# A change to a kernel

A Trainium2 kernel in raw Bass. Each change is traced through the code before it is run; then its result is given, and at the end why.

## The inputs

From the reference program:

~~~python
D_MODEL = 1024
BATCH = 1
SEQ = 256
DEPTH = 1
HEAD_DIM = 64
ROPE_THETA = 500000.0
LN_EPS = 1e-5
NSA_HEADS = 8
NSA_KV_HEADS = 2
CMP_LEN = 32
CMP_STRIDE = 16
CMP_HIDDEN = 128
SEL_BLOCK = 64
SEL_COUNT = 16
WINDOW = 512
NSA_Q_CHUNK = 64
FORCE_BONUS = 1e4
DSA_HEADS = 4
IDX_HEADS = 8
IDX_DIM = 32
DSA_TOPK_MAX = 256
DSA_Q_CHUNK = 128
MEM_HEADS = 4
MEM_LEN = 256
PEER_HEADS = 8
PEER_N_KEYS = 128
PEER_KEY_DIM = 256
PEER_TOPK = 16
PEER_CHUNK = 128
PEER_N_EXPERTS = PEER_N_KEYS * PEER_N_KEYS
DEEPNORM_ALPHA = (2.0 * DEPTH) ** 0.25
DEEPNORM_BETA = (8.0 * DEPTH) ** -0.25
IN_SPLITS = (
    NSA_HEADS * HEAD_DIM,
    6 * NSA_KV_HEADS * HEAD_DIM,
    3 * NSA_HEADS,
    DSA_HEADS * HEAD_DIM,
    2 * HEAD_DIM,
    IDX_HEADS * IDX_DIM,
    IDX_DIM,
    IDX_HEADS,
    MEM_HEADS * HEAD_DIM,
)
IN_WIDTH = sum(IN_SPLITS)
kernel_name = 'hybrid_nsa_dsa_mem_peer_deepnorm'
_drawn_inputs = setup_inputs
def setup_inputs(seed: int = 0) -> dict:
    key = jax.random.key(seed)
    ks = jax.random.split(key, 24)
    f32 = jnp.float32
    d = HEAD_DIM
    nrm = lambda k, shape, s: jax.random.normal(k, shape, f32) * s
    x = nrm(ks[0], (BATCH, SEQ, D_MODEL), 1.0)
    mem = nrm(ks[1], (BATCH, MEM_LEN, D_MODEL), 1.0)
    start = jax.random.randint(ks[2], (BATCH, 1), 0, 2048)
    positions = (start + jnp.arange(SEQ)[None, :]).astype(jnp.int32)
    half = PEER_KEY_DIM // 2
    return {
        'x': x,
        'mem': mem,
        'positions': positions,
        'w_in': nrm(ks[3], (DEPTH, D_MODEL, IN_WIDTH), D_MODEL ** -0.5),
        'nsa_pe_k': nrm(ks[4], (DEPTH, CMP_LEN, d), 0.1),
        'nsa_pe_v': nrm(ks[5], (DEPTH, CMP_LEN, d), 0.1),
        'nsa_cmp_w1_k': nrm(ks[6], (DEPTH, CMP_LEN * d, CMP_HIDDEN), (CMP_LEN * d) ** -0.5),
        'nsa_cmp_w2_k': nrm(ks[7], (DEPTH, CMP_HIDDEN, d), CMP_HIDDEN ** -0.5),
        'nsa_cmp_w1_v': nrm(ks[8], (DEPTH, CMP_LEN * d, CMP_HIDDEN), (CMP_LEN * d) ** -0.5),
        'nsa_cmp_w2_v': nrm(ks[9], (DEPTH, CMP_HIDDEN, d), CMP_HIDDEN ** -0.5),
        'w_mem_kv': nrm(ks[10], (DEPTH, D_MODEL, 2 * MEM_HEADS * d), D_MODEL ** -0.5),
        'w_out': nrm(ks[11], (DEPTH, D_MODEL, D_MODEL), D_MODEL ** -0.5 * DEEPNORM_BETA),
        'ln1_g': 1.0 + nrm(ks[12], (DEPTH, D_MODEL), 0.02),
        'ln1_b': nrm(ks[13], (DEPTH, D_MODEL), 0.02),
        'peer_w_query': nrm(ks[14], (DEPTH, D_MODEL, PEER_HEADS * PEER_KEY_DIM), D_MODEL ** -0.5),
        'peer_sub_keys_1': nrm(ks[15], (DEPTH, PEER_N_KEYS, half), half ** -0.5),
        'peer_sub_keys_2': nrm(ks[16], (DEPTH, PEER_N_KEYS, half), half ** -0.5),
        'peer_u': nrm(ks[17], (DEPTH, PEER_N_EXPERTS, D_MODEL), D_MODEL ** -0.5),
        'peer_v': nrm(ks[18], (DEPTH, PEER_N_EXPERTS, D_MODEL), DEEPNORM_BETA),
        'ln2_g': 1.0 + nrm(ks[19], (DEPTH, D_MODEL), 0.02),
        'ln2_b': nrm(ks[20], (DEPTH, D_MODEL), 0.02),
    }
def setup_inputs(seed=0):
    import zlib
    import numpy as np
    out = dict(_drawn_inputs(seed))
    spreads = {}
    factors = {'nsa_pe_k': 6.483, 'ln2_g': 2.842, 'ln2_b': 2.949}
    for name, (base, spread) in spreads.items():
        noise = np.random.default_rng([zlib.crc32(name.encode()), seed]).standard_normal(out[name].shape)
        drawn = base * np.exp(spread * noise) if base else spread * noise
        out[name] = jnp.asarray(drawn.astype(out[name].dtype))
    for name, factor in factors.items():
        out[name] = (out[name] * factor).astype(out[name].dtype)
    return out
~~~

## The kernel

This version passes the check below. Parts that the changes do not touch are left out, as marked.

~~~python
from contextlib import ExitStack
from itertools import chain
import numpy as np
import concourse.bass as bass
import concourse.mybir as mybir
F32 = mybir.dt.float32
F32R = mybir.dt.float32r
I32 = mybir.dt.int32
U32 = mybir.dt.uint32
ALU = mybir.AluOpType
ACT = mybir.ActivationFunctionType
AX_X = mybir.AxisListType.X
P = 128
D = 1024
S = 256
T = S // P
KD = D // P
HD = 64
SCALE = HD ** -0.5
# ... lines 20 to 26 left out
NK = 128
TK = 16
ALPHA = 2.0 ** 0.25
# ... lines 30 to 33 left out
PI_IN = 3.1415925
N0 = 41
NROUTE = 36
NTURN = 37
GN = S // 4
UR, UH = 5, 3
VR, VH = 8, 4
GB = 3
DVE_PAIR, ACT_PAIR = (0, 1), (2, 3)
POOL_FIRST = (2, 3)
# ... lines 44 to 49 stand in the diff
C_VC, C_VS, C_VW, C_VD, C_GATE, C_IW = 1504, 1632, 1760, 1888, 1952, 1976
C_ALL = 1984
N64 = 19
N32 = 9
CHUNKS = [(0, 512), (512, 512), (1024, 512), (1536, C_ALL - 1536)]
PROJ = [(0, 0), (1, 0), (0, 1), (0, 2), (0, 3), (1, 1), (1, 2), (1, 3)]
DONE = [5, 8]
NQ, KS, KW, DQ, KDD, IQ, IK, KC, VC = 0, 4, 5, 6, 8, 9, 11, 12, 14
SLOTS = 16
HK = TK // 2
# ... lines 60 to 73 left out
K_IOTA, K_ID, K_TRI, K_CB, K_FREQ = 0, 128, 256, 512, 512 + T * NC
K_ALL = K_FREQ + 12
def constants():
# ... lines 77 to 84 left out
    for at, half in ((0, 8), (8, 4)):
        c[:, K_FREQ + at:K_FREQ + at + half] = (500000.0 ** (-np.arange(half) / half)).astype(np.float32)
# ... lines 87 to 101 left out
A_RING = KD * D
# ... lines 103 to 126 left out
def peer_layer_kernel(nc, x, xT, memT, positions, w_tok, w_memq, w_memk, w_memv, w1k, w1v, w2k, w2v, peT,
                      w_out, ln1, wq, subk, uT, pv, ln2, consts, out):
    with ExitStack() as ctx:
        def sb(name, shape, dt=F32):
            return ctx.enter_context(nc.sbuf_tensor(name, shape, dt))
        def sem(name):
            return ctx.enter_context(nc.semaphore(name))
# ... lines 134 to 142 left out
        xs = sb("xs", [P, T, D])
# ... lines 144 to 152 left out
        lnst = sb("lnst", [P, T, 8])
        pos_i = sb("pos_i", [P, T], I32)
        ps = ctx.enter_context(nc.psum_tensor("ps", [P, 8, 512], F32))
        def ar(at, n):
            return arena[:, at:at + n]
# ... lines 158 to 190 left out
        w_t = ar(A_WIN, KD * C_ALL).rearrange("p (k n) -> p k n", k=KD)
# ... lines 192 to 198 left out
        w_mq = ar(A_WMQ, KD * 256).rearrange("p (k n) -> p k n", k=KD)
        w_o = ar(A_WOUT, KD * D).rearrange("p (k n) -> p k n", k=KD)
        ring = ar(A_RING, RING * 1024).rearrange("p (b n) -> p b n", b=RING)
        h = ar(A_H, T * C_ALL).rearrange("p (t n) -> p t n", t=T)
        mq = ar(A_MQ, 1536).rearrange("p (a b s) -> p a b s", a=3, b=2)
# ... lines 204 to 207 left out
        sc = [(rawf[:, 2048:4096] if t == 0 else ar(A_S1, 2048)).rearrange("p (b n) -> p b n", b=2 * PH)
# ... lines 209 to 215 left out
        rt = ar(A_RT, 960)
        flat = ar(A_RT, 960).rearrange("p (a l g b) -> p a l g b", a=2, l=LP, g=2)
        TT = ar(A_TT, SLOTS * S).rearrange("p (s t) -> p s t", s=SLOTS)
        xb = [ar(A_X, 512), ar(A_X + 512, 512), ar(A_X2, 512)]
        PT = ar(A_PT, 1024).rearrange("p (b n) -> p b n", b=2)
        rl = [ar(A_PT, 1024).rearrange("p (i a s) -> p i a s", i=4, a=2),
              ar(A_RING + 5 * 1024, 2048).rearrange("p (i a s) -> p i a s", i=4, a=2)]
        ocs = [oh[:, 1 - t, :, :, :].rearrange("p a b c -> p (a b c)") for t in range(T)]
        ghk = ar(A_CX, 32)
        ghv = ar(A_CX + 32, 256).rearrange("p (g j b) -> p g j b", g=2, j=4)
        vbd = ar(A_CX + 288, 512).rearrange("p (g j n) -> p g j n", g=2, j=4)
        pc = ar(A_CX + 800, 120).rearrange("p (h b) -> p h b", h=8)
        pcp = ar(A_CX + 920, 256).rearrange("p (h b) -> p h b", h=8)
        pcT = ar(A_CX + 1176, 512).rearrange("p (t g s) -> p t g s", t=T, g=2)
        score = xs[:, 1, 0:512].rearrange("p (t s) -> p t s", t=T)
        dbias = xs[:, 1, 512:1024].rearrange("p (t s) -> p t s", t=T)
        top8 = gcoef[:, 0:8]
        x1T = [ar(A_XT0, 1024).rearrange("p (k t) -> p k t", k=KD), ar(A_XT1, 1024).rearrange("p (k t) -> p k t", k=KD)]
        V = ar(A_V, 512).rearrange("p (t b k) -> p t b k", t=T, b=2 * PH)
        IX = ar(A_V + 512, 512).bitcast(U32).rearrange("p (t b k) -> p t b k", t=T, b=2 * PH)
        IF = ar(A_R, 256).rearrange("p (b k) -> p b k", b=2 * PH)
        cand = ar(A_R + 256, PH * NCAND).rearrange("p (h c) -> p h c", h=PH)
        cande = ar(A_R + 656, PH * NCAND).rearrange("p (h c) -> p h c", h=PH)
        tv = ar(A_R + 1056, 128).rearrange("p (h k) -> p h k", h=PH)
        ti = ar(A_R + 1184, 128).bitcast(U32).rearrange("p (h k) -> p h k", h=PH)
        tf = ar(A_R + 1312, 128).rearrange("p (h k) -> p h k", h=PH)
        gs = ar(A_R + 1440, 16)
        ex = ar(A_EX, 768).rearrange("p (t a s) -> p t a s", t=T, a=3)
        te = ar(A_EX + 768, 256).rearrange("p (t h k) -> p t h k", t=T, h=PH)
        eq = [ar(A_EQ, PH * HK * NLEAD), ar(A_EQ + PH * HK * NLEAD, PH * HK * NCAND)]
        assert A_END <= A_WMQ
        G = arena[:, :].rearrange("p (c t) -> p c t", c=NK)
        ln2_sb = ar(0, 2048).rearrange("p (a n) -> p a n", a=2)
# ... lines 249 to 254 stand in the diff
        l_first = [sem(f"l_first{k}") for k in range(KD // 2)]
        l_second = [sem(f"l_second{k}") for k in range(KD // 2)]
        l_w1, l_w2, l_wo, l_ln1 = sem("l_w1"), sem("l_w2"), sem("l_wo"), sem("l_ln1")
        l_ring = [sem(f"l_ring{b}") for b in range(RING)]
        l_sk, l_ln2 = sem("l_sk"), sem("l_ln2")
        warm_zero = sem("warm_zero")
        pe_proj, h_saved = sem("pe_proj"), sem("h_saved")
        x_hi, x_lo, wt_hi, wt_lo = sem("x_hi"), sem("x_lo"), sem("wt_hi"), sem("wt_lo")
        pe_memp, mem_saved = sem("pe_memp"), sem("mem_saved")
        dve_chain = sem("dve_chain")
# ... lines 265 to 281 left out
        pe_rT, rT_saved = sem("pe_rT"), sem("rT_saved")
        table_ready = sem("table_ready")
        pool_first, pool_hot = sem("pool_first"), sem("pool_hot")
        act_dist = sem("act_dist")
        act_lows, act_hot = sem("act_lows"), sem("act_hot")
        dve_hot, pe_g = sem("dve_hot"), sem("pe_g")
        low_saved = sem("low_saved")
        u_in = [sem(f"u_in{b}") for b in range(UR)]
        v_in = [sem(f"v_in{b}") for b in range(VR)]
        u_hi, u_lo, v_hi, v_lo = sem("u_hi"), sem("u_lo"), sem("v_hi"), sem("v_lo")
# ... lines 292 to 297 stand in the diff
        def sums(u):
            t, k, g, heads = UNITS[u]
            c = {"sel": 4 * g, "win": 8 + 4 * g, "dsa": 16, "mem": 20}[k]
            return [gden[:, t, c + j:c + j + 1] for j in heads]
        def last_of(t, k):
            return max(u for u in range(NU) if UNITS[u][0] == t and UNITS[u][1] == k)
        def nth(*event):
            return TURNS.index(event)
        def gate_banks(g):
            return slice(2 + 2 * (g % GB), 4 + 2 * (g % GB))
# ... lines 308 to 321 left out
        def _(sp):
            for k in range(0, KD, 2):
                sp.dma_start(xT_sb[:, k:k + 2, :], xT[:, k:k + 2, :]).then_inc(l_first[k // 2], 16)
                sp.dma_start(w_t[:, k:k + 2, 0:512], w_tok[:, k:k + 2, 0:512]).then_inc(l_first[k // 2], 16)
            for k in range(0, KD, 2):
                sp.dma_start(w_t[:, k:k + 2, 512:1024], w_tok[:, k:k + 2, 512:1024]).then_inc(l_second[k // 2], 16)
            for n, (c0, w) in list(enumerate(CHUNKS))[2:]:
                sp.dma_start(w_t[:, :, c0:c0 + w], w_tok[:, :, c0:c0 + w]).then_inc(l_w[n], 16)
            sp.dma_start(memT_sb, memT).then_inc(l_mT, 16)
            sp.wait_ge(pe_proj, T * len(CHUNKS) - 2)
            sp.dma_start(w_mk, w_memk).then_inc(l_wmk, 16)
            sp.dma_start(w_mv, w_memv).then_inc(l_wmv, 16)
            sp.wait_ge(pe_proj, T * len(CHUNKS) - 1)
            sp.dma_start(w1[:, 0], w1k).then_inc(l_w1, 16)
            sp.dma_start(w1[:, 1], w1v).then_inc(l_w1, 16)
            sp.wait_ge(pe_proj, T * len(CHUNKS))
            sp.dma_start(w_mq, w_memq).then_inc(l_wmq, 16)
            sp.dma_start(xs[:, 0, :], x[:, 0, :]).then_inc(l_x, 16)
            sp.dma_start(w_o, w_out).then_inc(l_wo, 16)
            def load_query(j):
                if j >= RING:
                    sp.wait_ge(pe_q, j - RING + 1)
                sp.dma_start(ring[:, j % RING, :], wq[j % (2 * PH)]).then_inc(l_ring[j % RING], 16)
            def load_u(c):
                if c >= UR:
                    sp.wait_ge(pe_h, c - UR + 1)
                sp.dma_start(u_raw(c), uT[c]).then_inc(u_in[c % UR], 16)
            for j in range(RING - 2):
                load_query(j)
            sp.wait_ge(pe_hid, 2)
            sp.dma_start(ln_sb, ln1.partition_broadcast(P)).then_inc(l_ln1, 16)
            sp.wait_ge(idx_read, 16)
            for j in range(RING - 2, RING):
                load_query(j)
            sp.wait_ge(neg_ready, last_of(1, "dsa") + 1)
            sp.dma_start(xs[:, 1, :], x[:, 1, :]).then_inc(l_x, 16)
            for j in range(RING, 22):
                load_query(j)
            sp.wait_ge(pe_mix, 2 * T)
            sp.wait_ge(x1_ready, 2)
# ... lines 362 to 365 left out
            sp.wait_ge(topped, 1)
# ... lines 367 to 369 left out
                load_query(j)
            for c in range(UR, NK):
                load_u(c)
            for c in range(NK):
                if c == 0:
                    sp.wait_ge(pe_g, GN)
                elif c == 2:
                    sp.wait_ge(pre_gated, GN)
                elif 4 <= c < VR:
                    sp.wait_ge(pe_h, (NK - 2, NK - 1, NK, NK - 4)[c - 4])
# ... lines 380 to 391 stand in the diff
            pool.dma_start(pos_i[:, :], positions).then_inc(l_pos, 16)
            pool.dma_start(pe_sb, peT).then_inc(l_pe, 16)
            pool.dma_start(w2k_sb, w2k).then_inc(l_w2, 16)
            pool.dma_start(w2v_sb, w2v).then_inc(l_w2, 16)
            pool.dma_start(subk_sb, subk).then_inc(l_sk, 16)
            def onehots(g):
                if g >= 2:
                    pool.wait_ge(pe_g, g - 1)
                for q in POOL_FIRST:
                    ins = nc.gpsimd.tensor_scalar(pair[:, g % 2, q, 1, :], iota, tbl[:, 4 * g + q, 0:1], None, ALU.is_equal)
                    if q == POOL_FIRST[-1]:
                        ins.then_inc(pool_first, 1)
                for q in [q for q in range(4) if q not in ACT_HOT[g % len(ACT_HOT)]]:
                    ins = nc.gpsimd.tensor_scalar(hot2[:, g % 2, q, :], iota, tbl[:, 4 * g + q, 1:2], None, ALU.is_equal)
                ins.then_inc(pool_hot, 1)
            pool.wait_ge(table_ready, 1)
            for g in range(GN):
# ... lines 409 to 414 stand in the diff
                return nc.tensor.matmul(o, lhsT, rhs, start=start, stop=stop, skip_group_check=True)
            def advance(work, n):
                for _ in range(n):
                    next(work, None)
            def project_first():
                for k in range(KD):
                    if k % 2 == 0:
                        pe.wait_ge(l_first[k // 2], 32)
                    for t in range(T):
                        last = mm(ps[:, 4 + t, :], xT_sb[:, k, t * P:(t + 1) * P], w_t[:, k, 0:512], k == 0, k == KD - 1)
                        if k == KD - 1:
                            last.then_inc(pe_proj, 1)
            def project(i0, i1):
                for i in range(i0, i1):
                    t, n = PROJ[i]
                    c0, w = CHUNKS[n]
# ... lines 431 to 437 left out
                    for k in range(KD):
# ... lines 439 to 441 left out
                        ts = slice(t * P, (t + 1) * P)
                        products = ((xT_hi[:, k, ts], w_hi[n][:, k, :]), (xT_lo[:, k, ts], w_hi[n][:, k, :]),
                                    (xT_hi[:, k, ts], w_lo[:, k, c0:c0 + w]))
# ... lines 445 to 479 left out
            def turn_tokens():
                pe.wait_ge(l_const, 16)
                pe.wait_ge(roped, 1)
                for s, (kind, c0) in enumerate(src):
                    a = h[:, 0, c0:c0 + P] if kind == "h" else dup[:, c0:c0 + P]
# ... lines 485 to 487 left out
            def turn_later(q):
# ... lines 489 to 492 left out
                for s, (kind, c0) in list(enumerate(src))[4 * q:4 * q + 4]:
                    a = h[:, 1, c0:c0 + P] if kind == "h" else dup[:, c0:c0 + P]
                    last = nc.tensor.transpose(ps[:, 3, (s % 4) * P:(s % 4 + 1) * P], a, ident)
                last.then_inc(pe_tr, 1)
            def index_scores():
                pe.wait_ge(tr_saved, 4)
                for i in range(IDX_H):
                    r = slice(32 * (i % 4), 32 * (i % 4) + 32)
# ... lines 501 to 503 left out
            def index_later(part):
# ... lines 505 to 508 left out
                for a in range(2):
                    for i in (2 * part, 2 * part + 1):
                        r = slice(32 * i, 32 * i + 32)
# ... lines 512 to 552 left out
            def scores(u0):
                jobs = []
                for u in (u0, u0 + 1):
# ... lines 556 to 569 left out
                    for i, j in enumerate(heads):
                        if k in ("sel", "win"):
                            r = slice(64 * g, 64 * g + 64)
                            ops = (TT[r, NQ + j, q0:q1], TT[r, KS if k == "sel" else KW, 0:w])
                        elif k == "dsa":
                            r = slice(64 * (j % 2), 64 * (j % 2) + 64)
                            ops = (TT[r, DQ + j // 2, q0:q1], TT[r, KDD, 0:w])
                        else:
                            r = slice(64 * (j % 2), 64 * (j % 2) + 64)
# ... lines 579 to 592 left out
            def outputs(u):
# ... lines 594 to 602 left out
                for i, j in enumerate(heads):
                    for b in range(nb):
# ... lines 605 to 614 left out
                        else:
                            c0 = (0 if k == "dsa" else S) + j * HD
                            o = ps[:, 7, c0:c0 + HD]
# ... lines 618 to 631 left out
            def mix(t):
# ... lines 633 to 638 left out
                for part in parts:
                    pe.wait_ge(pT_saved, nth("o", t, part) + 1)
                    for half in range(2):
                        for k in range(4 * part, 4 * part + 4):
                            first, final = (part, k % 4) == (parts[0], 0), (part, k % 4) == (parts[1], 3)
                            last = mm(ps[:, 4 * (1 - t) + half, :], oT[t][:, k * P:(k + 1) * P],
                                      w_o[:, k, half * 512:(half + 1) * 512], first, final)
# ... lines 646 to 648 left out
            def turn_x1(t):
# ... lines 650 to 653 left out
                for part in range(2):
                    for i in range(4):
                        last = nc.tensor.transpose(ps[:, 6 + part, i * P:(i + 1) * P],
                                                   xs[:, t, (4 * part + i) * P:(4 * part + i + 1) * P], ident)
# ... lines 658 to 801 left out
            def expert_in(c):
# ... lines 803 to 805 left out
                for k in range(KD):
                    ks = slice(k * P, (k + 1) * P)
# ... lines 808 to 818 left out
            def gates(g):
# ... lines 820 to 822 left out
                if g >= GB:
                    pe.wait_ge(pre_gated, g - GB + 1)
# ... lines 825 to 830 left out
            for c in range(NK):
                if c == NTURN:
                    turn_routes()
                for g in range(GN):
                    if GROUP_AT[g] == c:
                        gates(g)
                expert_in(c)
            def expert_out(c):
                pe.wait_ge(v_lo, c + 1)
                pe.wait_ge(a_lo, c + 1)
                vh, vl = hi[:, v_hi_slot(c), :], lo[:, v_slot(c), :]
                for t in range(T):
# ... lines 843 to 851 stand in the diff
                for c in range(NK - NT, NK):
                    pe.wait_ge(v_lo, c + 1)
                    pe.wait_ge(a_lo, c + 1)
                    vh, vl, at_ = hi[:, v_hi_slot(c), :], lo[:, v_slot(c), :], a_tail[:, c - NK + NT, :, t * P:(t + 1) * P]
                    for m, (part, v) in enumerate(((0, vh), (0, vl), (1, vh))):
                        for half in halves:
                            last = mm(ps[:, 4 + 2 * t + half, :], at_[:, part, :], v[:, half * 512:(half + 1) * 512],
                                      False, c == NK - 1 and m == 2)
                last.then_inc(pe_tail, 1)
        @block.scalar
        def _(act):
# ... lines 863 to 865 left out
            def save_projection(t, n):
                c0, w = CHUNKS[n]
                i = PROJ.index((t, n))
                act.wait_ge(pe_proj, i + 1)
                nc.scalar.copy(h[:, t, c0:c0 + w], ps[:, 4 + i % 2, 0:w]).then_inc(h_saved, 1)
                if n == len(CHUNKS) - 1:
                    nc.scalar.activation(gate[:, t, :, :].rearrange("p h b -> p (h b)"),
                                         ps[:, 4 + i % 2, C_GATE - 1536:C_GATE - 1536 + 24], ACT.Exp, scale=-1.0
# ... lines 874 to 902 left out
            def cmp_exp(t):
                act.wait_ge(cx_ready, t + 1)
                nc.scalar.activation(pc, pc, ACT.Exp, scale=SCALE).then_inc(cx_exp, 1)
# ... lines 906 to 909 left out
            def exps(u):
# ... lines 911 to 913 left out
                for i in range(len(heads)):
                    c = 4 * (u % 4) + i
                    o = xb[u % 3][:, i * w:(i + 1) * w]
                    ins = nc.scalar.activation(o, ps[:, u % 2, i * w:(i + 1) * w] if k == "mem" else o, ACT.Exp,
                                               bias=gneg[:, c:c + 1], scale=SCALE, accum_out=sums(u)[i])
# ... lines 919 to 929 left out
            def root(t):
                act.wait_ge(var1, t + 1)
                nc.scalar.activation(lnst[:, t, 4:5], mean1[:, t, 1:2], ACT.Sqrt, bias=lnst[:, t, 7:8]).then_inc(root1, 1)
# ... lines 933 to 952 left out
            def split_tokens(t):
                if t == 0:
                    for half in l_first:
                        act.wait_ge(half, 32)
                ts = slice(t * P, (t + 1) * P)
                nc.scalar.copy(xT_hi[:, :, ts], xT_sb[:, :, ts]).then_inc(x_hi, 1)
            def split_chunk(n):
                c0, w = CHUNKS[n]
                if n > 1:
                    act.wait_ge(l_w[n], 16)
                for k in range(0, KD, 2):
                    if n == 1:
                        act.wait_ge(l_second[k // 2], 16)
                    nc.scalar.copy(w_hi[n][:, k:k + 2, :], w_t[:, k:k + 2, c0:c0 + w]).then_inc(wt_hi, 1)
# ... lines 967 to 1049 left out
            root(0)
            save_x1_turn(0)
            for j in range(4 * PH):
                if j == 2:
                    root(1)
# ... lines 1055 to 1079 left out
            def pairs(g):
# ... lines 1081 to 1086 left out
                for o, code in hots:
                    nc.scalar.activation(o, iota, ACT.Abs, scale=-1.0, bias=code).then_inc(act_dist, 1)
                act.wait_ge(pool_first, g + 1)
                for q in ACT_PAIR:
                    nc.scalar.activation(pair[:, g % 2, q, 0, :], pair[:, g % 2, q, 1, :].bitcast(F32), ACT.Copy,
                                         scale=tbl[:, 4 * g + q, 2:3]).then_inc(act_lows, 1)
                for n, (o, code) in enumerate(hots):
                    act.wait_ge(act_dist, before + n + 1)
                    nc.scalar.activation(o, o.bitcast(F32), ACT.Relu, scale=-1.0, bias=1.0)
                for n, q in enumerate(ACT_PAIR):
                    act.wait_ge(act_lows, len(ACT_PAIR) * g + n + 1)
                    ins = nc.scalar.activation(pair[:, g % 2, q, 1, :], pair[:, g % 2, q, 1, :].bitcast(F32), ACT.Copy,
                                               scale=tbl[:, 4 * g + q, 3:4])
                ins.then_inc(act_hot, 1)
            def save_low(g):
                act.wait_ge(pe_g, g + 1)
                if g >= 2:
# ... lines 1104 to 1109 stand in the diff
                    act.wait_ge(pe_h, NK - 3 + c)
                else:
                    act.wait_ge(pe_y, c - VH + 1)
                nc.scalar.copy(hi[:, v_hi_slot(c), :], raw[:, v_slot(c), :]).then_inc(v_hi, 1)
            for c in range(NK):
                gelu(c)
                if c + UH == NROUTE - 1:
                    route_exp()
                if c == NTURN - 1:
                    save_routes()
                if c == NTURN:
                    pairs(0)
                for g in range(GN):
                    if GROUP_AT[g] == c + 1:
                        save_low(g)
                for g in range(1, GN):
                    if GROUP_AT[g] == c + 2:
                        pairs(g)
                if c + UH < NK:
# ... lines 1129 to 1134 stand in the diff
                    nc.scalar.activation(lnst[:, 0, 6:7], lnst[:, 0, 4:5], ACT.Sqrt)
# ... lines 1136 to 1141 stand in the diff
            count = [0]
            def did(ins):
                count[0] += 1
                ins.then_inc(dve_chain, 1)
            def settle():
                dve.wait_ge(dve_chain, count[0])
            v.memset(xb[0], 0.0).then_inc(warm_zero, 1)
            dve.wait_ge(l_const, 16)
            dve.wait_ge(l_pos, 16)
            did(v.tensor_copy(posf, pos_i[:, :]))
            settle()
            for t in range(T):
                did(v.tensor_scalar(ang[:, t, :], kc[:, K_FREQ:K_FREQ + 12], posf[:, t:t + 1], None, ALU.mult))
            settle()
            did(v.tensor_scalar(turns, ang, 1.0 / (2 * np.pi), MAGIC, ALU.mult, ALU.add))
            settle()
            did(v.tensor_scalar(turns, turns, -MAGIC, None, ALU.add))
            settle()
            for part in TWO_PI:
                did(v.scalar_tensor_tensor(out=ang, in0=turns, scalar=-part, in1=ang, op0=ALU.mult, op1=ALU.add))
# ... lines 1162 to 1165 left out
            did(v.tensor_scalar(ang, ang, float(np.float32(np.pi / 2)), None, ALU.add))
            settle()
            did(v.scalar_tensor_tensor(out=ang, in0=sinv, scalar=float(np.float32(-2 * np.pi)), in1=ang,
                                       op0=ALU.mult, op1=ALU.add))
# ... lines 1170 to 1172 left out
            v.tensor_scalar(turns, turns, 0.0, None, ALU.add).then_inc(ang_ready, 1)
# ... lines 1174 to 1177 left out
            did(v.memset(lnst[:, :, 7:8], EPS))
            settle()
            v.memset(ghk, 0.0).then_inc(pad_zero, 1)
            def rest_tokens(t):
                dve.wait_ge(x_hi, t + 1)
                ts = slice(t * P, (t + 1) * P)
                v.tensor_tensor(xT_lo[:, :, ts], xT_sb[:, :, ts], xT_hi[:, :, ts].bitcast(F32), ALU.subtract).then_inc(x_lo, 1)
            def rest_chunk(n):
                c0, w = CHUNKS[n]
                for k in range(0, KD, 2):
                    dve.wait_ge(wt_hi, 4 * (n - 1) + k // 2 + 1)
                    v.tensor_tensor(w_lo[:, k:k + 2, c0:c0 + w], w_t[:, k:k + 2, c0:c0 + w],
                                    w_hi[n][:, k:k + 2, :].bitcast(F32), ALU.subtract).then_inc(wt_lo, 1)
# ... lines 1191 to 1194 left out
            def rope(t):
                dve.wait_ge(h_saved, DONE[t])
                jobs = []
                for c0, heads, hd, f0, r0 in ((0, N64, HD, 0, 0), (C_IQ, N32, IDX_D, 8, 608)):
                    half = hd // 8
                    hv = h[:, t, c0:c0 + heads * hd].rearrange("p (h d) -> p h d", h=heads)
                    x1, x2 = hv[:, :, 0:half], hv[:, :, half:2 * half]
                    cs = cosv[:, t, f0:f0 + half].unsqueeze(1).to_broadcast([P, heads, half])
                    sn = sinv[:, t, f0:f0 + half].unsqueeze(1).to_broadcast([P, heads, half])
                    n = heads * half
                    tmp = [rt[:, r0 + m * n:r0 + (m + 1) * n].rearrange("p (h d) -> p h d", h=heads)
                           for m in range(4)]
                    did(v.tensor_tensor(tmp[0], x1, cs, ALU.mult))
                    did(v.tensor_tensor(tmp[1], x2, sn, ALU.mult))
                    did(v.tensor_tensor(tmp[2], x2, cs, ALU.mult))
                    did(v.tensor_tensor(tmp[3], x1, sn, ALU.mult))
                    jobs.append((x1, x2, tmp))
                settle()
                for x1, x2, tmp in jobs:
                    did(v.tensor_tensor(x1, tmp[0], tmp[1], ALU.subtract))
                    did(v.tensor_tensor(x2, tmp[2], tmp[3], ALU.add))
# ... lines 1216 to 1218 left out
                for d0, c0, g, n, w in ((0, C_KD, 1, 2, HD), (128, C_IK, 1, 4, IDX_D), (256, C_KC, 2, 2, HD),
                                        (512, C_VC, 2, 2, HD)):
                    for gg in range(g):
                        o = dup[:, d0 + gg * n * w:d0 + (gg + 1) * n * w].rearrange("p (n w) -> p n w", n=n)
                        did(v.tensor_copy(o, h[:, t, c0 + gg * w:c0 + (gg + 1) * w].unsqueeze(1)
                                          .to_broadcast([P, n, w])))
                settle()
                v.tensor_scalar(iw[:, t, :], h[:, t, C_IW:C_IW + IDX_H], (IDX_H * IDX_D) ** -0.5, None, ALU.mult
# ... lines 1227 to 1230 left out
                did(v.tensor_scalar(gt, gt, 1.0, None, ALU.add))
                settle()
                did(v.reciprocal(gt, gt))
            def index_sum(t):
                w = width(t, "idx")
                tri = kc[:, K_TRI + S - w:K_TRI + S]
                for n, i in enumerate((0, 4, 1, 5, 2, 6, 3, 7)):
# ... lines 1238 to 1240 left out
                    v.scalar_tensor_tensor(out=score[:, t, 0:w], in0=rl[t][:, i % 4, i // 4, :],
                                           scalar=iw[:, t, i:i + 1], in1=tri if n == 0 else score[:, t, 0:w],
                                           op0=ALU.mult, op1=ALU.add).then_inc(idx_read, 1)
# ... lines 1244 to 1250 left out
            def index_bias(t):
                w = width(t, "idx")
                did(v.tensor_scalar(dbias[:, t, 0:w], score[:, t, 0:w], TAKEN, NEG, ALU.not_equal, ALU.mult))
                settle()
                did(v.tensor_tensor(dbias[:, t, 0:w], dbias[:, t, 0:w], kc[:, K_TRI + S - w:K_TRI + S], ALU.add))
                settle()
            def compress_input():
                dve.wait_ge(l_pe, 16)
                dve.wait_ge(tr_saved, 8)
                for a in range(2):
                    s0 = KC if a == 0 else VC
                    for g in range(2):
                        src = bass.AP(TT.tensor, TT[:, s0 + g, :].offset, [list(TT.ap[0]), [2, LP], [CMP_STRIDE, NC]])
                        ins = v.tensor_tensor(flat[:, a, :, g, :], src,
                                              pe_sb[:, a, :].unsqueeze(2).to_broadcast([P, LP, NC]), ALU.add)
                    ins.then_inc(flat_ready, 1)
            def compress_save():
# ... lines 1268 to 1270 left out
                for g in range(2):
                    for j in range(4):
                        r = slice(32 * j, 32 * j + 32)
                        ins = v.tensor_copy(vbd[r, g, j, :], ps[r, 3, 128 + g * HD:128 + (g + 1) * HD])
                ins.then_inc(kv_saved, 1)
            def cmp_shift(t):
# ... lines 1277 to 1279 left out
                for g in range(2):
                    did(v.tensor_tensor(pc[:, 4 * g:4 * g + 4, :], s[:, g, :, 0:NC], cb, ALU.add))
# ... lines 1282 to 1286 left out
                v.tensor_tensor(pc, pc, cmax.unsqueeze(2).to_broadcast([P, 8, NC]), ALU.subtract
                                ).then_inc(cx_ready, 1)
            def cmp_probs(t):
                dve.wait_ge(cx_exp, t + 1)
                did(v.tensor_reduce(cmax, pc, AX_X, ALU.add))
# ... lines 1292 to 1294 left out
                did(v.reciprocal(cmax, cmax))
                settle()
                did(v.tensor_tensor(cmax, cmax, gate[:, t, :, 0], ALU.mult))
# ... lines 1298 to 1300 left out
                v.tensor_tensor(pcp[:, :, 0:NC], pc, cmax.unsqueeze(2).to_broadcast([P, 8, NC]), ALU.mult
                                ).then_inc(cp_ready, 1)
            def maxima(u):
# ... lines 1304 to 1308 left out
                c = slice(4 * (u % 4), 4 * (u % 4) + len(heads))
                if k == "mem":
                    did(v.tensor_reduce(gmax[:, c], ps[:, u % 2, :].rearrange("p (h s) -> p h s", h=2), AX_X, ALU.max))
                else:
                    bias = dbias[:, t, 0:w] if k == "dsa" else kc[:, K_TRI + S - w:K_TRI + S]
                    for i in range(len(heads)):
                        did(v.tensor_tensor_reduce(out=xb[u % 3][:, i * w:(i + 1) * w], in0=ps[:, u % 2, i * w:(i + 1) * w],
                                                   in1=bias, scale=1.0, scalar=TAKEN, op0=ALU.add, op1=ALU.max,
                                                   accum_out=gmax[:, 4 * (u % 4) + i:4 * (u % 4) + i + 1]))
                settle()
                v.tensor_scalar(gneg[:, c], gmax[:, c], -SCALE, None, ALU.mult).then_inc(neg_ready, 1)
            def weights(t, k):
                dve.wait_ge(exp_done, last_of(t, k) + 1)
                c = {"sel": slice(0, 8), "win": slice(8, 16), "mem": slice(16, 24)}[k]
                did(v.reciprocal(grec[:, t, c], gden[:, t, c]))
                settle()
                if k != "mem":
                    did(v.tensor_tensor(grec[:, t, c], grec[:, t, c], gate[:, t, :, 1 if k == "sel" else 2], ALU.mult))
                    settle()
            def scale_selected(t):
# ... lines 1329 to 1331 left out
                v.tensor_tensor(ocs[t][:, 0:512].rearrange("p (h d) -> p h d", h=8),
                                ps[:, 6, :].rearrange("p (h d) -> p h d", h=8),
                                grec[:, t, 0:8].unsqueeze(2).to_broadcast([P, 8, HD]), ALU.mult).then_inc(nsa_scaled, 1)
            def add_window(t):
                dve.wait_ge(pe_pv, last_of(t, "win") + 1)
                dve.wait_ge(nsa_scaled, 2 * t + 1)
                for hh in range(8):
                    cs = slice(hh * HD, (hh + 1) * HD)
                    ins = v.scalar_tensor_tensor(out=ocs[t][:, cs], in0=ps[:, 6, cs], scalar=grec[:, t, 8 + hh:9 + hh],
                                                 in1=ocs[t][:, cs], op0=ALU.mult, op1=ALU.add)
                ins.then_inc(nsa_scaled, 1)
            def add_compressed(t):
                dve.wait_ge(nsa_scaled, 2 * t + 2)
                dve.wait_ge(pe_co, t + 1)
                v.tensor_tensor(ocs[t][:, 0:512], ps[:, 3, :], ocs[t][:, 0:512], ALU.add).then_inc(cmp_added, 1)
                dve.wait_ge(cmp_added, t + 1)
            def scale_pair(t):
                dve.wait_ge(pe_pv, last_of(t, "mem") + 1)
                v.tensor_tensor(ocs[t][:, 512:1024].rearrange("p (h d) -> p h d", h=8),
                                ps[:, 7, :].rearrange("p (h d) -> p h d", h=8),
                                grec[:, t, 16:24].unsqueeze(2).to_broadcast([P, 8, HD]), ALU.mult).then_inc(pair_scaled, 1)
            def norm_sum(t):
                for half in range(2):
                    cs = slice(half * 512, (half + 1) * 512)
                    dve.wait_ge(pe_mix, 2 * t + half + 1)
                    did(v.scalar_tensor_tensor(out=xs[:, t, cs], in0=xs[:, t, cs], scalar=ALPHA,
                                               in1=ps[:, 4 * (1 - t) + half, :], op0=ALU.mult, op1=ALU.add))
                    settle()
                    did(v.bn_stats(bnst1[:, t, half, :], xs[:, t, cs]))
                settle()
                v.bn_aggr(mean1[:, t, :], bnst1[:, t, :, :]).then_inc(var1, 1)
            def norm_centre(t):
                dve.wait_ge(var1, t + 1)
                for half in range(2):
                    cs = slice(half * 512, (half + 1) * 512)
                    did(v.scalar_tensor_tensor(out=xs[:, t, cs], in0=xs[:, t, cs], scalar=mean1[:, t, 0:1],
                                               in1=ln_sb[:, 0, cs], op0=ALU.subtract, op1=ALU.mult))
            def norm_scale(t):
                dve.wait_ge(root1, t + 1)
                did(v.reciprocal(lnst[:, t, 5:6], lnst[:, t, 4:5]))
                settle()
                for half in range(2):
                    cs = slice(half * 512, (half + 1) * 512)
                    ins = v.scalar_tensor_tensor(out=xs[:, t, cs], in0=xs[:, t, cs], scalar=lnst[:, t, 5:6],
                                                 in1=ln_sb[:, 1, cs], op0=ALU.mult, op1=ALU.add)
                ins.then_inc(x1_ready, 1)
            def split_x1(t):
# ... lines 1379 to 1382 left out
                v.tensor_tensor(a[:, :, 1, :], x1T[t], a[:, :, 0, :].bitcast(F32), ALU.subtract).then_inc(x1_split, 1)
            filled = [0]
            def fill(n=1):
                for _ in range(n):
                    c = filled[0]
                    dve.wait_ge(u_hi, c + 1)
                    v.tensor_tensor(u_rest_of(c), u_raw(c), hi[:, c % UH, :].bitcast(F32), ALU.subtract).then_inc(u_lo, 1)
# ... lines 1390 to 1486 left out
            def route(t):
# ... lines 1488 to 1493 left out
                did(v.tensor_scalar(i1, i1, float(NK), None, ALU.mult))
                settle()
                for r0, r, c0, c1, at0 in RUNS:
                    c = c1 - c0
                    sl = slice(at0, at0 + r * c)
                    for o, a1, a2 in ((cand, v1, v2), (cande, i1, i2)):
                        did(v.tensor_tensor(o[:, :, sl].rearrange("p h (r c) -> p h r c", r=r),
                                            a1[:, :, r0:r0 + r].unsqueeze(3).to_broadcast([P, PH, r, c]),
                                            a2[:, :, c0:c1].unsqueeze(2).to_broadcast([P, PH, r, c]), ALU.add))
# ... lines 1503 to 1506 left out
                v.tensor_tensor(te[:, t], tv, tv[:, :, 0:1].to_broadcast([P, PH, TK]), ALU.subtract).then_inc(g_shift, 1)
                did(v.tensor_copy(tf, ti))
                settle()
                for part, h0, h1 in ((0, 0, PH), (1, 0, PH // 2), (1, PH // 2, PH)):
# ... lines 1511 to 1519 left out
                    did(v.tensor_tensor(eqh, eqh, cande[:, h0:h1, 0:n].unsqueeze(2).to_broadcast([P, nh, HK, n]), ALU.mult))
# ... lines 1521 to 1523 left out
                    did(v.tensor_reduce(tfp, eqh, AX_X, ALU.add))
# ... lines 1525 to 1527 left out
                did(v.tensor_scalar(ex[:, t, 0, :], tfl, 1.0 / NK, -(NK - 1) / (2.0 * NK), ALU.mult, ALU.add))
                settle()
                did(v.tensor_scalar(ex[:, t, 0, :], ex[:, t, 0, :], MAGIC, None, ALU.add))
                settle()
                did(v.tensor_scalar(ex[:, t, 0, :], ex[:, t, 0, :], -MAGIC, None, ALU.add))
                settle()
                did(v.scalar_tensor_tensor(out=ex[:, t, 1, :], in0=ex[:, t, 0, :], scalar=-float(NK), in1=tfl,
                                           op0=ALU.mult, op1=ALU.add))
# ... lines 1536 to 1542 left out
            v.tensor_scalar(lnst[:, 0, 6:7], lnst[:, 0, 7:8], 0.0, None, ALU.add).then_inc(topped, 1)
# ... lines 1544 to 1547 left out
            for t in range(T):
                dve.wait_ge(g_exp, t + 1)
                did(v.tensor_reduce(gs[:, 0:PH], te[:, t], AX_X, ALU.add))
                settle()
                did(v.reciprocal(gs[:, PH:2 * PH], gs[:, 0:PH]))
                settle()
                v.tensor_tensor(ex[:, t, 2, :].rearrange("p (h k) -> p h k", h=PH), te[:, t],
                                gs[:, PH:2 * PH].unsqueeze(2).to_broadcast([P, PH, TK]), ALU.mult
                                ).then_inc(route_ready, 1)
            def tables():
# ... lines 1558 to 1560 left out
                v.tensor_tensor(tbl[:, :, 2], tbl[:, :, 2], tbl[:, :, 3], ALU.subtract).then_inc(table_ready, 1)
                dve.wait_ge(table_ready, 1)
            def onehots(g):
                if g >= 2:
                    dve.wait_ge(pe_g, g - 1)
                for q in DVE_PAIR:
                    for part in range(2):
                        ins = v.tensor_scalar(pair[:, g % 2, q, part, :], iota, tbl[:, 4 * g + q, 0:1],
                                              tbl[:, 4 * g + q, 2 + part:3 + part], ALU.is_equal, ALU.mult)
                ins.then_inc(dve_hot, 1)
            def gate_group(g):
# ... lines 1572 to 1576 left out
                did(v.tensor_tensor(both_low[:, 0:k, :], high[:, 0:k, :], both_low[:, 0:k, :], ALU.add))
                v.tensor_tensor(a[:, k:NK, :], high[:, k:NK, :], both_low[:, k:NK, :], ALU.add)
                settle()
                dve.wait_ge(gelu_done, k)
                v.tensor_tensor(a[:, 0:k, :], both_low[:, 0:k, :], a[:, 0:k, :], ALU.mult).then_inc(pre_gated, 1)
            def block_gate(c):
                n = gated_by(c)
                dve.wait_ge(gelu_done, c + 1)
                dve.wait_ge(pre_gated, n // 4)
                a = arena[:, c * S:c * S + n]
                v.tensor_tensor(a, gel[:, c % 2, 0:n], a, ALU.mult).then_inc(gated, 1)
# ... lines 1588 to 1595 left out
            def v_rest(c):
                dve.wait_ge(v_hi, c + 1)
                v.tensor_tensor(lo[:, v_slot(c), :], raw[:, v_slot(c), :], hi[:, v_hi_slot(c), :].bitcast(F32),
                                ALU.subtract).then_inc(v_lo, 1)
            def a_split(c):
                if c == 0:
                    dve.wait_ge(pre_gated, GN)
                if c >= N0:
                    dve.wait_ge(gated, c - N0 + 1)
                if 2 <= c < NK - NT:
                    dve.wait_ge(pe_y, c - 1)
                a = arena[:, c * S:(c + 1) * S]
                o = ahl[:, c % 2, :, :] if c < NK - NT else a_tail[:, c - NK + NT, :, :]
                v.tensor_copy(o[:, 0, :], a).then_inc(a_hi, 1)
                dve.wait_ge(a_hi, c + 1)
                v.tensor_tensor(o[:, 1, :], a, o[:, 0, :].bitcast(F32), ALU.subtract).then_inc(a_lo, 1)
            for c in range(N0, NK + 1):
                if filled[0] < NK:
                    fill()
                for g in range(1, GN):
                    if GROUP_AT[g] == c + 1:
                        onehots(g)
                for g in range(GN):
                    if GROUP_AT[g] == c:
                        gate_group(g)
                if c > N0:
                    block_gate(c - 1)
                if NK - 2 <= c < NK:
                    a_split(c - NK + 2)
                    v_rest(c - NK + 2)
            for c in range(2, NK):
                a_split(c)
# ... lines 1628 to 1654 stand in the diff
    a = {k: np.ascontiguousarray(v) for k, v in inputs.items()}
    def rows(w):
        return np.ascontiguousarray(w.reshape(-1, P, w.shape[-1]).transpose(1, 0, 2))
    w = a["w_in"][0]
    ends = np.cumsum([512, 768, 24, 256, 128, 256, 32, 8, 256])
    nq, kv, gt, dq, dkv, iq, ik, iwt, mqw = np.split(w, ends[:-1], axis=1)
    nq = nq.reshape(D, 2, 4, HD).transpose(0, 2, 1, 3).reshape(D, 512)
    kv = kv.reshape(D, 6, 128)
    tok = np.concatenate([nq, kv[:, 0], kv[:, 2], kv[:, 4], dq, dkv[:, :HD], iq, ik,
                          kv[:, 1], kv[:, 3], kv[:, 5], dkv[:, HD:], gt, iwt], axis=1)
# ... lines 1665 to 1669 left out
    arrays = {
# ... lines 1671 to 1677 left out
        "wq": np.ascontiguousarray(wq.reshape(KD, P, 2 * PH, P).transpose(2, 1, 0, 3)).reshape(2 * PH, P, D),
        "subk": np.ascontiguousarray(np.stack([a["peer_sub_keys_1"][0].T, a["peer_sub_keys_2"][0].T], axis=1)),
        "uT": np.ascontiguousarray(a["peer_u"][0].reshape(NK, P, KD, P).transpose(0, 3, 2, 1)).reshape(NK, P, D),
        "pv": a["peer_v"][0].reshape(NK, P, D),
# ... lines 1682 to 1687 left out
    out = nc.dram_tensor("out", [S, D], F32, kind="ExternalOutput").ap()
    peer_layer_kernel(nc, out=out, **args)
    r = _run(nc, [{f"in_{n}": np.ascontiguousarray(v) for n, v in arrays.items()}], core_ids=[0])
    return r.results[0]["out"].reshape(1, S, D)
~~~

## The check

Each version is built for the chip and then run in the instruction-level simulator with its race detector on. The run must end, and the outputs must be finite and agree with the reference within bounds. A version can fail by a data race, a semaphore race, a deadlock, NaN or inf, wrong values, a read of memory that it has not written, or a refusal by the build. The simulator fills memory that was never written with NaN and refuses most reads of bytes that still belong to an earlier tile.

## Change 1, to the kernel above

~~~diff
--- before.py
+++ after.py
@@ -44,6 +44,7 @@
 ACT_HOT = ((0,), ())
 GROUP_AT = [N0 + g * 21 // 16 for g in range(GN)]
 NT = 4
+LAST = 768
 MAGIC = 1.5 * 2 ** 23
 C_NQ, C_KC, C_KS, C_KW, C_DQ, C_KD = 0, 512, 640, 768, 896, 1152
 C_IQ, C_IK = 1216, 1472
@@ -249,6 +250,7 @@
         a_tail = nc.alloc_sbuf_tensor_at("a_tail", [P, NT, 2, S], F32R, offset=slab_at - 4 * (A_ALL - 2048))
         bnst = ar(4096, T * 12).rearrange("p (t a n) -> p t a n", t=T, a=2)
         mean2 = ar(4096 + 12 * T, T * 2).rearrange("p (t n) -> p t n", t=T)
+        last_cols = ar(4352, D - LAST)
         l_const, l_pos, l_pe, l_x = sem("l_const"), sem("l_pos"), sem("l_pe"), sem("l_x")
         l_mT, l_wmk, l_wmv, l_wmq = (sem(n) for n in ("l_mT", "l_wmk", "l_wmv", "l_wmq"))
         l_w = [sem(f"l_wtok{n}") for n in range(len(CHUNKS))]
@@ -292,6 +294,8 @@
         pe_h, gelu_done, pre_gated, gated = sem("pe_h"), sem("gelu_done"), sem("pre_gated"), sem("gated")
         a_hi, a_lo, pe_y = sem("a_hi"), sem("a_lo"), sem("pe_y")
         pe_tail, var2, root2 = sem("pe_tail"), sem("var2"), sem("root2")
+        y_base, shift2, last_scaled, last_times = sem("y_base"), sem("shift2"), sem("last_scaled"), sem("last_times")
+        last_ready = sem("last_ready")
         y_ready, stored = sem("y_ready"), sem("stored")
         def width(t, k):
             return MEM if k == "mem" else P * (t + 1)
@@ -380,12 +384,17 @@
                 elif c >= VR:
                     sp.wait_ge(pe_y, c - VR + 1)
                 sp.dma_start(raw[:, v_slot(c), :], pv[c]).then_inc(v_in[c % VR], 16)
-            for t in range(T):
-                for half in range(2):
-                    cs = slice(half * 512, (half + 1) * 512)
-                    sp.wait_ge(y_ready, 2 * t + half + 1)
-                    sp.dma_start(out[t * P:(t + 1) * P, cs], xs[:, t, cs]).then_inc(stored, 16)
-            sp.wait_ge(stored, 32 * T)
+            for half in range(2):
+                cs = slice(half * 512, (half + 1) * 512)
+                sp.wait_ge(y_ready, half + 1)
+                sp.dma_start(out[0:P, cs], xs[:, 0, cs]).then_inc(stored, 16)
+            for half in range(2):
+                cs = slice(half * LAST // 2, (half + 1) * LAST // 2)
+                sp.wait_ge(y_ready, half + 3)
+                sp.dma_start(out[P:2 * P, cs], xs[:, 1, cs]).then_inc(stored, 16)
+            sp.wait_ge(last_ready, 1)
+            sp.dma_start(out[P:2 * P, LAST:D], xs[:, 1, LAST:D]).then_inc(stored, 16)
+            sp.wait_ge(stored, 80)
         @block.gpsimd
         def _(pool):
             pool.dma_start(kc[:, :], consts).then_inc(l_const, 16)
@@ -409,6 +418,10 @@
                 onehots(g)
             pool.wait_ge(a_lo, KD)
             pool.dma_start(ln2_sb, ln2.partition_broadcast(P)).then_inc(l_ln2, 16)
+            pool.wait_ge(last_scaled, 1)
+            nc.gpsimd.tensor_tensor(last_cols, last_cols, ln2_sb[:, 0, LAST:D], ALU.mult).then_inc(last_times, 1)
+            pool.wait_ge(last_times, 1)
+            nc.gpsimd.tensor_tensor(xs[:, 1, LAST:D], last_cols, ln2_sb[:, 1, LAST:D], ALU.add).then_inc(last_ready, 1)
         @block.tensor
         def _(pe):
             def mm(o, lhsT, rhs, start, stop):
@@ -843,9 +856,9 @@
                     for m, (part, v) in enumerate(((0, vh), (0, vl), (1, vh))):
                         for half in range(2):
                             last = mm(ps[:, 4 + 2 * t + half, :], ahl[:, c % 2, part, t * P:(t + 1) * P],
-                                      v[:, half * 512:(half + 1) * 512], c == 0 and m == 0, c == NK - 1 and m == 2)
+                                      v[:, half * 512:(half + 1) * 512], False, False)
                 last.then_inc(pe_y, 1)
-            pe.wait_ge(pre_gated, GN)
+            pe.wait_ge(y_base, 2 * T)
             for c in range(NK - NT):
                 expert_out(c)
             for t, halves in ((0, (0, 1)), (1, (0,)), (1, (1,))):
@@ -1104,6 +1117,11 @@
                     act.wait_ge(pre_gated, g - 1)
                 nc.scalar.copy(low[:, g % 2], ps[:, gate_banks(g), :].rearrange("p b (q a c) -> p a c (b q)", q=2, a=2)[:, 0]
                                ).then_inc(low_saved, 1)
+            def base_of_sums(t):
+                act.wait_ge(pre_gated, GN)
+                for half in range(2):
+                    nc.scalar.activation(ps[:, 4 + 2 * t + half, :], xs[:, t, half * 512:(half + 1) * 512], ACT.Copy,
+                                         scale=ALPHA).then_inc(y_base, 1)
             def v_split(c):
                 act.wait_ge(v_in[c % VR], (c // VR + 1) * 16)
                 if c < VH:
@@ -1129,6 +1147,8 @@
                     u_split(c + UH)
                 if c >= NK - VH:
                     v_split(c - NK + VH)
+                if c >= NK - T:
+                    base_of_sums(c - NK + T)
             for c in range(VH, NK):
                 v_split(c)
                 if c == NK - 8:
@@ -1136,6 +1156,9 @@
             for t in range(T):
                 act.wait_ge(var2, t + 1)
                 nc.scalar.activation(lnst[:, t, 4:5], mean2[:, t, 1:2], ACT.Sqrt, bias=lnst[:, t, 7:8]).then_inc(root2, 1)
+            act.wait_ge(shift2, 1)
+            nc.scalar.activation(last_cols, ps[:, 7, LAST - 512:512], ACT.Identity, scale=lnst[:, 1, 5:6], bias=lnst[:, 1, 2:3]
+                                 ).then_inc(last_scaled, 1)
         @block.vector
         def _(dve):
             v = nc.vector
@@ -1628,27 +1651,40 @@
                 v_rest(c)
             did(v.memset(lnst[:, :, 7:8], EPS))
             dve.wait_ge(l_ln2, 16)
-            for t in range(T):
+            def spread(t):
                 for half in range(2):
-                    cs = slice(half * 512, (half + 1) * 512)
                     dve.wait_ge(pe_tail, 1 if t == 0 else 2 + half)
-                    did(v.scalar_tensor_tensor(out=xs[:, t, cs], in0=xs[:, t, cs], scalar=ALPHA,
-                                               in1=ps[:, 4 + 2 * t + half, :], op0=ALU.mult, op1=ALU.add))
-                    settle()
-                    did(v.bn_stats(bnst[:, t, half, :], xs[:, t, cs]))
+                    did(v.bn_stats(bnst[:, t, half, :], ps[:, 4 + 2 * t + half, :]))
                 settle()
                 v.bn_aggr(mean2[:, t, :], bnst[:, t, :, :]).then_inc(var2, 1)
                 dve.wait_ge(var2, t + 1)
-                for half in range(2):
-                    cs = slice(half * 512, (half + 1) * 512)
-                    did(v.scalar_tensor_tensor(out=xs[:, t, cs], in0=xs[:, t, cs], scalar=mean2[:, t, 0:1],
-                                               in1=ln2_sb[:, 0, cs], op0=ALU.subtract, op1=ALU.mult))
-                    if half == 0:
-                        dve.wait_ge(root2, t + 1)
-                        did(v.reciprocal(lnst[:, t, 5:6], lnst[:, t, 4:5]))
-                    settle()
-                    v.scalar_tensor_tensor(out=xs[:, t, cs], in0=xs[:, t, cs], scalar=lnst[:, t, 5:6],
-                                           in1=ln2_sb[:, 1, cs], op0=ALU.mult, op1=ALU.add).then_inc(y_ready, 1)
+            def centre(t, c0, c1):
+                did(v.scalar_tensor_tensor(out=xs[:, t, c0:c1],
+                                           in0=ps[:, 4 + 2 * t:6 + 2 * t, :].rearrange("p b n -> p (b n)")[:, c0:c1],
+                                           scalar=mean2[:, t, 0:1], in1=ln2_sb[:, 0, c0:c1], op0=ALU.subtract, op1=ALU.mult))
+            def root(t):
+                dve.wait_ge(root2, t + 1)
+                did(v.reciprocal(lnst[:, t, 5:6], lnst[:, t, 4:5]))
+                settle()
+            def scale_add(t, c0, c1):
+                v.scalar_tensor_tensor(out=xs[:, t, c0:c1], in0=xs[:, t, c0:c1], scalar=lnst[:, t, 5:6],
+                                       in1=ln2_sb[:, 1, c0:c1], op0=ALU.mult, op1=ALU.add).then_inc(y_ready, 1)
+            spread(0)
+            centre(0, 0, 512)
+            root(0)
+            scale_add(0, 0, 512)
+            centre(0, 512, D)
+            settle()
+            scale_add(0, 512, D)
+            spread(1)
+            centre(1, 0, LAST // 3)
+            root(1)
+            v.scalar_tensor_tensor(out=lnst[:, 1, 2:3], in0=mean2[:, 1, 0:1], scalar=-1.0, in1=lnst[:, 1, 5:6],
+                                   op0=ALU.mult, op1=ALU.mult).then_inc(shift2, 1)
+            centre(1, LAST // 3, LAST)
+            settle()
+            scale_add(1, 0, LAST // 2)
+            scale_add(1, LAST // 2, LAST)
 def kernel(**inputs):
     import concourse.bacc as _bacc
     from concourse.bass_utils import run_bass_kernel_spmd as _run
~~~

### Trace

1. The diff, hunk by hunk.
 - `LAST = 768` is a new constant.
 - `last_cols = ar(4352, D - LAST)` names arena floats 4352 to 4607.
 - Five semaphores are new: `y_base`, `shift2`, `last_scaled`, `last_times`, `last_ready`.
 - SP: the row-block 1 store becomes three stores (0:384, 384:768, 768:1024), and the final wait is `stored` 80.
 - Pool: two `tensor_tensor` on `last_cols` and `xs[:, 1, 768:1024]`.
 - PE: all `expert_out` matmuls get start False, and the entry wait becomes `y_base` 4.
 - ACT: `base_of_sums` writes PSUM banks 4 to 7; a late Identity reads bank 7 columns 256:512.
 - DVE: the last norm now reads PSUM directly, in `spread` and `centre`.

2. Space and aliasing of `last_cols`. `ln2_sb` is 0:2048, `bnst` 4096:4120, `mean2` 4120:4124, so 4352:4608 meets none of these. It is gate block 17 of the arena, since 17*256 = 4352. Its last reader is `a_split(17)` on DVE, which precedes `shift2` on the same queue; later `settle()` calls drain the chain, and the block's `a_hi` and `a_lo` values feed matmuls whose `pe_tail` DVE has awaited. ACT writes it only after `shift2`. The exact base of `a_tail` rests on an omitted line, but its 2048 floats are consumed before `pe_tail` 3, which precedes `shift2` too.

3. Can the seed collide with a gate group in banks 4 to 7? `GROUP_AT[63]` is 41 + 1323//16 = 123. `base_of_sums(0)` runs at c = 126 and `(1)` at c = 127, each behind `act.wait_ge(pre_gated, GN)`. The `pre_gated` increment follows a `settle()` over the printed part of `gate_group`. `pre_gated` 64 therefore stands after the last PSUM reads shown there, and the PE group precedes them. `expert_in` has omitted output lines, so its banks cannot be named from the print.

4. Does the moved PE wait deadlock? At c = 127 ACT first runs `gelu(127)`, then `v_split(3)`, whose waits are `v_in` for SP's load and `pe_h` at most 128. Neither needs `expert_out`. Gate group 63 needs `onehots(63)` at DVE c = 122, `pairs(63)` at ACT c = 121 and `save_low(63)` at ACT c = 122, all ahead of c = 126. Four increments of `y_base` then release PE. The old `pre_gated` wait is implied by them.

5. Are written bits set where the seed lies? The Trainium skill's PSUM page says that a ScalarE write does not change those bits, and that a matmul without the first flag adds only where they are set. Before the change each bank began with `c == 0 and m == 0`; now every flag is False. The bits in banks 4 to 7 are what the gate matmuls left. The `save_low` view, `b (q a c)`, puts two tokens in one bank, 256 columns each. If both tokens' matmuls carry the first flag, the second clears the first's bits and half the seed would be overwritten. The flags are in omitted lines of `gates`, so this remains a risk that the print cannot settle.

6. Does the seed read the right data? `xs[:, t, :]` holds x1, the old residual operand, and `scale=ALPHA` matches the old multiply. DVE overwrites `xs` only after `pe_tail`, which follows `y_base`. The residual is counted once, because the DVE norm no longer adds it before `bn_stats`.

7. The first row block on DVE. `spread(0)` awaits `pe_tail` 1, reads banks 4 and 5, settles, aggregates and awaits `var2` 1. PE may then be writing banks 6 and 7, which are different banks. `centre(0, 0, 512)` is covered by the `settle()` in `root(0)`; `centre(0, 512, D)` by its own. The second block reads bank 6 at `pe_tail` 2 and bank 7 at 3, so PE is finished by then.

8. The scalar operands of the last columns. `lnst[:, 1, 5:6]` is settled in `root(1)`; `lnst[:, 1, 2:3]` is written by the instruction that increments `shift2`, and ACT waits for it. Identity gives scale*y − mean*scale, the correct centred value. Pool multiplies by gain, waits `last_times`, then adds bias. Pool's operands are all in SBUF. Its read of `ln2_sb` is ordered through DVE's `l_ln2` wait, `shift2` and `last_scaled`.

9. Stores. `y_ready` rises 1, 2, 3, 4 on one engine; the waits are 1, 2, 3, 4. The `settle()` after `centre(1, 256, 768)` covers both `centre(1)` parts before `scale_add(1, 0, 384)`. Five stores of 16 give 80. These counts agree.

10. What runs beside the ACT read? The order on DVE is: `.then_inc(shift2, 1)`, then `centre(1, LAST // 3, LAST)`, which is `centre(1, 256, 768)`. Its `in0` is the flattened banks 6 and 7: columns 256:512 lie in bank 6 and 512:768 in bank 7, columns 0:256. No wait stands between. ACT, released by `shift2`, reads `ps[:, 7, LAST - 512:512]`, which is bank 7, columns 256:512, on all 128 partitions.

11. Does anything order these two reads? ACT waits only for `shift2`, which precedes the DVE read. DVE waits only on `dve_chain` afterwards, never on `last_scaled`. So both engines may be in bank 7 together in every quadrant. The columns are disjoint and both are reads. The PSUM page nevertheless counts reads against reads, disjoint columns of one bank included, as a collision that the hardware does not arbitrate. DVE spends its first 256 elements in bank 6, which delays the clash but orders nothing.

12. Remaining operand legality: PSUM tensor inputs to `scalar_tensor_tensor` are one per instruction, the seed's PSUM output is fp32, and ACT pointer operands are `[P, 1]`. None is illegal by the printed rules.

13. Weighing. The visible fault is the unordered pair of step 11, a bank conflict between ScalarE and VectorE in bank 7. It exists for every schedule as a missing order, though a detector that ignores read pairs would pass it. The hidden-flag risk of step 5 would appear as wrong values. The forecast is that the version is rejected for the bank conflict, with real uncertainty about how the detector treats two reads.

Verdict before the run: it fails with a data race (chance of passing: 42 in 100).

### Result

The version failed with a data race.

~~~text
PsumBankConflict: PSUM bank conflict (core 0): Activation READ(ps) and the earlier DVE READ(ps) both use PSUM bank 7, partitions 0-31, and nothing orders them: the earlier instruction is DVE instruction #1713 and engine Activation is only synchronized with DVE instructions through #1712.
Prior Instruction I-13455 : DVE TensorScalarPtr out=[dt.float32@xs_set+1280:[[2048, 128], [1, 512]]] in=[dt.float32@ps_set+3328:[[4096, 128], [1, 512]], dt.float32@arena_set+4122:[[32768, 128], [1, 1]], dt.float32@arena_set+256:[[32768, 128], [1, 512]]] op0=AluOpType.subtract reverse0=False op1=AluOpType.mult reverse1=False apply_transpose=False is_tensor_scalar_addr=False is_scalar_tensor_tensor=True is_tensor_tensor_scan=False negate_second_output=False  update:S[dve_chain]++1
Current Instruction I-10353 : ACT Activation wait:S[shift2]>=1 out=[dt.float32@arena_set+4352:[[32768, 128], [1, 256]]] in=[dt.float32@ps_set+3840:[[4096, 128], [1, 256]], dt.float32@lnst_set+10:[[16, 128], [1, 1]], dt.float32@lnst_set+13:[[16, 128], [1, 1]], 0] func=ActivationFunctionType.Identity  update:S[last_scaled]++1
~~~

## Trying a fix

Steps 10 and 11 found this. DVE #1713, `centre(1, LAST // 3, LAST)`, reads from ps+3328 into bank 7; ACT reads ps+3840 there, synchronized only through #1712, the `shift2` increment. DVE's bank 7 columns must be read before `shift2`, leaving only bank 6 after it.

~~~diff
--- before.py
+++ after.py
@@ -1678,9 +1678,9 @@
             scale_add(0, 512, D)
             spread(1)
-            centre(1, 0, LAST // 3)
+            centre(1, 512, LAST)
             root(1)
             v.scalar_tensor_tensor(out=lnst[:, 1, 2:3], in0=mean2[:, 1, 0:1], scalar=-1.0, in1=lnst[:, 1, 5:6],
                                    op0=ALU.mult, op1=ALU.mult).then_inc(shift2, 1)
-            centre(1, LAST // 3, LAST)
+            centre(1, 0, 512)
             settle()
             scale_add(1, 0, LAST // 2)
~~~

Columns 512:768 are now read before `shift2` and settled in `root(1)`. Columns 0:512 lie wholly in bank 6, beside ACT's bank 7 read. The two pieces still cover 0:768, the last settle precedes both `scale_add` calls, and no count changes. The remaining risk is step 5: if the left-out gate matmuls leave written bits clear, the seed is overwritten and wrong values appear. Chance of passing: 77 in 100.

The patched version passed the check.

The run confirms that the conflict is gone; the patched version was not run on a chip. The patch cures the fault and adds no wait. It gives up only the handoff before any bank 7 centring: DVE now reads columns 512:768 first, while its bank 6 work stays free beside ACT. "must be read before `shift2`" is too strong: a DVE wait on `last_scaled` would also order them. No other printed place needs mending.

## Why change 1 failed

The deciding rule, in the message and on the PSUM page, is that two engines must not use one bank and quadrant unordered, reads and disjoint columns included. In the kernel before the change, only DVE read these banks after `pe_tail`.

A chip would be harmed whenever the reads overlap: the page measured ScalarE read against VectorE read raising the collision error, mostly with wrong data. This kernel on a chip: not run.

The trace in hindsight. Steps 10 and 11 decided it, and they hold. Step 3 is loose on one reason: the `settle()` in `gate_group` waits only up to the last instruction issued through `did`, and the printed `v.tensor_tensor(a[:, k:NK, :], high[:, k:NK, :], ...)` comes after that one, so it is not covered. That instruction precedes the `pre_gated` increment only by its place in the DVE queue.

The result settles the doubt in step 13: this checker counts an unordered pair of reads. Step 5 rested on left-out flags in `gates`. The patched version keeps the seed and the False flags, so its pass closes that risk for the simulator; the chip's bits remain not run. Step 3 likewise could not name the banks of `expert_in`, and the pass shows no conflict there in the simulator.

To carry over. When a change gives a second engine part of a PSUM bank, list every later access the first engine makes to that bank after the handoff semaphore, with flattened column ranges cut at 512 fp32. Count reads against reads, disjoint columns too. An access in the same bank and quadrant must be ordered with the second engine's access, either by completing before the handoff or by a later wait; an access in another bank or quadrant needs no such order.
